# A change to a kernel

A Trainium2 kernel in Tile for eight cores. Each change is traced through the code before it is run; then its result is given, and at the end why.

## The inputs

From the reference program:

~~~python
D_MODEL = 1024
BATCH = 1
SEQ = 256
DEPTH = 2
N_RET_HEADS = 4
RET_QK_DIM = D_MODEL // N_RET_HEADS
RET_V_DIM = 2 * RET_QK_DIM
RET_QK_TOTAL = N_RET_HEADS * RET_QK_DIM
RET_V_TOTAL = N_RET_HEADS * RET_V_DIM
RET_IN_WIDTH = 2 * RET_QK_TOTAL + 2 * RET_V_TOTAL
RET_CHUNK = 128
ROPE_BASE = 10000.0
POOL_WINDOWS = (2, 4, 8, 16)
POOL_GROUPS = len(POOL_WINDOWS)
POOL_GROUP_WIDTH = D_MODEL // POOL_GROUPS
D_FF = ((8 * D_MODEL // 3 + 255) // 256) * 256
N_EXPERTS = 8
TOP_K = 2
D_FF_EXPERT = 7 * D_MODEL // 2
MOE_BLOCK = 256
N_MOD = 6
EPS = 1e-6
N_A = (DEPTH + 1) // 2
N_B = DEPTH // 2
kernel_name = 'hybrid_retention_pool_moe_adaln'
_drawn_inputs = setup_float32
def setup_float32(seed: int = 0) -> dict:
    key = jax.random.key(0)
    ks = jax.random.split(key, 24)
    f32 = jnp.float32
    nrm = lambda k, shape, s: jax.random.normal(k, shape, f32) * s
    D = D_MODEL
    return {
        'x': nrm(ks[0], (BATCH, SEQ, D), 1.0),
        'c': nrm(ks[1], (BATCH, D), 1.0),
        'ada_w': nrm(ks[2], (DEPTH, D, N_MOD * D), 0.5 * D ** -0.5),
        'ada_b': nrm(ks[3], (DEPTH, N_MOD * D), 0.01),
        'norm_gain': 1.0 + nrm(ks[4], (DEPTH, 2, D), 0.05),
        'ret_w_in': nrm(ks[5], (N_A, D, RET_IN_WIDTH), D ** -0.5),
        'ret_gn_gain': 1.0 + nrm(ks[6], (N_A, RET_V_TOTAL), 0.05),
        'ret_w_out': nrm(ks[7], (N_A, RET_V_TOTAL, D), RET_V_TOTAL ** -0.5),
        'ffn_w_gate': nrm(ks[8], (N_A, D, D_FF), D ** -0.5),
        'ffn_w_up': nrm(ks[9], (N_A, D, D_FF), D ** -0.5),
        'ffn_w_down': nrm(ks[10], (N_A, D_FF, D), D_FF ** -0.5),
        'pool_w': nrm(ks[11], (N_B, POOL_GROUPS, POOL_GROUP_WIDTH, POOL_GROUP_WIDTH), POOL_GROUP_WIDTH ** -0.5),
        'pool_b': nrm(ks[12], (N_B, POOL_GROUPS, POOL_GROUP_WIDTH), 0.01),
        'pool_scale': 1.0 + nrm(ks[13], (N_B, D), 0.1),
        'moe_router': nrm(ks[14], (N_B, D, N_EXPERTS), D ** -0.5),
        'moe_w_gate': nrm(ks[15], (N_B, N_EXPERTS, D, D_FF_EXPERT), D ** -0.5),
        'moe_w_up': nrm(ks[16], (N_B, N_EXPERTS, D, D_FF_EXPERT), D ** -0.5),
        'moe_w_down': nrm(ks[17], (N_B, N_EXPERTS, D_FF_EXPERT, D), D_FF_EXPERT ** -0.5),
        'final_norm_gain': 1.0 + nrm(ks[18], (D,), 0.05),
    }
def setup_float32(seed=0):
    import zlib
    import numpy as np
    out = dict(_drawn_inputs(seed))
    spreads = {}
    factors = {'ada_b': 3.062, 'ret_gn_gain': 5.315, 'pool_b': 23.048, 'pool_scale': 2.676}
    for name, (base, spread) in spreads.items():
        noise = np.random.default_rng([zlib.crc32(name.encode()), seed]).standard_normal(out[name].shape)
        drawn = base * np.exp(spread * noise) if base else spread * noise
        out[name] = __import__('jax').numpy.asarray(drawn.astype(out[name].dtype))
    for name, factor in factors.items():
        out[name] = (out[name] * factor).astype(out[name].dtype)
    return out
def setup_inputs():
    return {k: jnp.asarray(v).astype(jnp.bfloat16) for k, v in setup_float32(0).items()}
~~~

## The kernel

This version passes the check below.

~~~python
import numpy as np
import ml_dtypes
import concourse.bass as bass
from concourse import mybir
A8 = ("core_a", "core_b", "hbm")
BF = mybir.dt.bfloat16
F32 = mybir.dt.float32
ALU = mybir.AluOpType
ACT = mybir.ActivationFunctionType
AX = mybir.AxisListType
G8 = [list(range(8))]
EPS = 1e-6
def input_shard_spec():
    return {
        "ret_gn_gain": (None, A8),
        "ret_w_out": (None, A8, None),
        "ffn_w_gate": (None, None, A8),
        "ffn_w_up": (None, None, A8),
        "ffn_w_down": (None, A8, None),
        "pool_w": (None, ("core_a", "core_b"), None, "hbm"),
        "pool_b": (None, ("core_a", "core_b"), "hbm"),
        "pool_scale": (None, A8),
        "moe_router": (None, A8, None),
        "moe_w_gate": (None, A8, None, None),
        "moe_w_up": (None, A8, None, None),
        "moe_w_down": (None, A8, None, None),
    }
def _consts():
    bf = ml_dtypes.bfloat16
    half = 128
    inv = 10000.0 ** (-np.arange(half, dtype=np.float64) / half)
    ang = inv[:, None] * np.arange(256)[None, :]
    cs = np.concatenate([np.cos(ang), np.cos(ang), np.sin(ang), np.sin(ang)], axis=1)
    ident = np.eye(128)
    lstrict = np.triu(np.ones((128, 128)), 1)
    iota = np.tile(np.arange(128)[None, :], (128, 1))
    zsel = np.zeros((128, 240))
    for p in range(128):
        zsel[p, 112 + 4 * (p % 16)] = 1.0
    x3sel = np.zeros((128, 2, 64))
    for r in range(8):
        for a in range(16):
            x3sel[r * 16 + a, r % 2, a * 4 + r // 2] = 1.0
    x3w = np.zeros((128, 2, 192))
    x3w[:, :, 64:128] = x3sel
    qsum = np.zeros((128, 128))
    for p in range(128):
        for q in range(128):
            if p // 4 == q // 4:
                qsum[p, q] = 1.0
    shared_a = np.concatenate([ident], axis=1)
    shared_b = cs
    shared_c = np.concatenate([lstrict, iota, zsel, x3w.reshape(128, 384), qsum], axis=1)
    t = np.arange(256)
    dec = np.zeros((4, 128, 2, 256))
    band = np.zeros((4, 128, 2, 256))
    for h in range(4):
        lg = np.log1p(-(2.0 ** (-5.0 - h)))
        w = (2, 4, 8, 16)[h]
        for j in range(256):
            d = np.where(t >= j, np.exp(lg * np.maximum(t - j, 0)), 0.0) / 16.0
            dec[h, j % 128, j // 128] = d
            b = np.where((t >= j) & (t - j < w), 1.0 / np.minimum(t + 1.0, w), 0.0)
            b[j] -= 1.0
            band[h, j % 128, j // 128] = b
    oh = np.zeros((8, 128, 8))
    for k in range(8):
        oh[k, :, k] = 1.0
    f = lambda a: np.ascontiguousarray(a.astype(bf))
    return dict(a=f(shared_a), b=f(shared_b), c=f(shared_c), dec=f(dec), band=f(band),
                oh=np.ascontiguousarray(oh.astype(np.float32)))
def kernel(tc, ins, outs):
    E = mybir.EngineType
    with tc.manual_schedule(engines={E.PE, E.Activation, E.DVE, E.Pool, E.SP}):
        _kernel(tc, ins, outs)
def _kernel(tc, ins, outs):
    nc = tc.nc
    C = _consts()
    T = {k: nc.inline_tensor(v, name="cst_" + k) for k, v in C.items()}
    SYNC = mybir.DependencyInfo(mybir.DependencyClass.Sync, mybir.DependencyReason.DATA)
    with (tc.sbuf_pool(name="main", bufs=1) as P, tc.sbuf_pool(name="wts", bufs=18) as W,
          tc.psum_pool(name="ps", bufs=7) as PS):
        def blk():
            return W.tile([128, 4096], BF, tag="w8", name="w8")
        def bank(dtype=F32):
            return PS.tile([128, 512 if dtype == F32 else 1024], dtype, tag="b", name="bk")
        def mm(out, l, r, start, stop):
            nc.tensor.matmul(out, lhsT=l, rhs=r, start=start, stop=stop)
        def tl(shape, dt, name, tag=None, bufs=None):
            if tag is None:
                return P.tile(shape, dt, name=name)
            return P.tile(shape, dt, tag=tag, bufs=bufs, name=name)
        def t1(shape, dt, name):
            return tl(shape, dt, name, "t1", 10)
        def t2(shape, dt, name):
            return tl(shape, dt, name, "t2", 4)
        def th(shape, dt, name):
            return tl(shape, dt, name, "thb", 6)
        V, A, G = nc.vector, nc.scalar, nc.gpsimd
        c8 = tl([8, 128], BF, "c8")
        A.dma_start(out=c8[:], in_=ins["c"].rearrange("o (a f) -> (o a) f", a=8))
        ident = tl([128, 128], BF, "ident")
        A.dma_start(out=ident[:], in_=T["a"][:, :])
        rows = tl([128, 128], BF, "rows")
        G.dma_start(out=rows[0:96], in_=ins["ada_b"].rearrange("l (m f) -> (l m) f", f=128))
        G.dma_start(out=rows[96:128], in_=ins["norm_gain"].rearrange("l j (s f) -> (l j s) f", f=128))
        stream = []
        def sload(out, in_):
            i = nc.sync.dma_start(out=out, in_=in_)
            n = len(stream)
            depth = 3 if n < 68 else 5
            if n >= depth:
                tc.add_manual_dep(i.ins, stream[n - depth].ins.name, SYNC, reason="stream depth")
            stream.append(i)
            return i
        def part_(t, o, n, **kw):
            v = t[:, o:o + n]
            return v.rearrange("p (a f) -> p a f", **kw) if kw else v
        def kload(dst, src, pieces):
            n = dst.shape[1]
            st = n // pieces
            for i in range(pieces):
                sload(dst[:, i * st:(i + 1) * st], src[:, i * st:(i + 1) * st])
        adv = [ins["ada_w"][l].rearrange("(kc p) f -> p kc f", p=128) for l in range(2)]
        BX = blk()
        xf = part_(BX, 0, 2048, a=2)
        xsrc = ins["x"][0].rearrange("(c p) f -> p c f", p=128)
        kload(xf, xsrc, 2)
        pid = nc.sync.partition_id()
        hid = nc.sync.snap(pid // 2)
        B0 = blk()
        aA = part_(B0, 0, 2048, a=8)
        kload(aA, adv[0][:, :, bass.ds(pid * 256, 256)], 2)
        win = ins["ret_w_in"][0].rearrange("(kc p) f -> p kc f", p=128)
        B1 = blk()
        wq, wk = part_(B1, 0, 2048, a=8), part_(B1, 2048, 2048, a=8)
        kload(wq, win[:, :, bass.ds(hid * 256, 256)], 2)
        kload(wk, win[:, :, bass.ds(hid * 256 + 1024, 256)], 2)
        cs = part_(B0, 2048, 1024, a=4)
        sload(cs, T["b"].rearrange("p (a f) -> p a f", a=4))
        B2 = blk()
        wvg = part_(B2, 0, 4096, a=8)
        for i in range(2):
            sload(wvg[:, i * 4:i * 4 + 4, 0:256], win[:, i * 4:i * 4 + 4, bass.ds(pid * 256 + 2048, 256)])
            sload(wvg[:, i * 4:i * 4 + 4, 256:512], win[:, i * 4:i * 4 + 4, bass.ds(pid * 256 + 4096, 256)])
        dec = part_(B0, 3072, 512, a=2)
        sload(dec, T["dec"][bass.ds(hid, 1)].rearrange("o p c f -> (o p) c f"))
        xin = tl([128, 2, 128], BF, "xin")
        BB = blk()
        aB = part_(BB, 0, 4096, a=8)
        kload(aB, adv[0][:, :, bass.ds(pid * 512 + 2048, 512)], 4)
        B3 = blk()
        wo = part_(B3, 0, 2048, a=2)
        kload(wo, ins["ret_w_out"][0].rearrange("(c p) f -> p c f", p=128), 2)
        sload(xin[:], xsrc[:, :, bass.ds(pid * 128, 128)])
        BC, BD = blk(), blk()
        aC = part_(BC, 0, 4096, a=8)
        kload(aC, adv[1][:, :, bass.ds(pid * 768, 512)], 4)
        aD = part_(BD, 0, 2048, a=8)
        kload(aD, adv[1][:, :, bass.ds(pid * 768 + 512, 256)], 2)
        B4, B5, B6 = blk(), blk(), blk()
        fg = part_(B4, 0, 2816, a=8)
        kload(fg, ins["ffn_w_gate"][0].rearrange("(kc p) f -> p kc f", p=128), 2)
        fu = part_(B5, 0, 2816, a=8)
        kload(fu, ins["ffn_w_up"][0].rearrange("(kc p) f -> p kc f", p=128), 2)
        fd = part_(B6, 0, 3072, a=3)
        kload(fd[:, 0:2], ins["ffn_w_down"][0, 0:256].rearrange("(c p) f -> p c f", p=128), 2)
        sload(fd[0:96, 2], ins["ffn_w_down"][0, 256:352])
        pw = tl([128, 2, 128], BF, "pw")
        sload(pw[:], ins["pool_w"][0, 0].rearrange("(c p) f -> p c f", p=128))
        band = tl([128, 2, 256], BF, "band")
        sload(band[:], T["band"][bass.ds(hid, 1)].rearrange("o p c f -> (o p) c f"))
        rw = tl([128, 8], BF, "rw")
        sload(rw[:], ins["moe_router"][0])
        cc_ = tl([128, 1008], BF, "cc_")
        sload(cc_[:], T["c"][:, :])
        lstrict, iota = cc_[:, 0:128], cc_[:, 128:256]
        zsel, qsum = cc_[:, 256:496], cc_[:, 880:1008]
        x3w = cc_[:, 496:880].rearrange("p (h f) -> p h f", h=2)
        qsf = tl([128, 128], F32, "qsf")
        WG = ins["moe_w_gate"][0, 0].rearrange("(kc p) f -> p kc f", p=128)
        WU = ins["moe_w_up"][0, 0].rearrange("(kc p) f -> p kc f", p=128)
        WD = ins["moe_w_down"][0, 0].rearrange("(b p) f -> p b f", p=128)
        NG = 7
        moe_w = []
        def load_moe(g):
            tg, tu, td = (part_(blk(), 0, 4096, a=a) for a in (8, 8, 4))
            kload(tg, WG[:, :, g * 512:g * 512 + 512], 4)
            kload(tu, WU[:, :, g * 512:g * 512 + 512], 4)
            kload(td, WD[:, g * 4:g * 4 + 4, :], 4)
            moe_w.append((tg, tu, td))
        for g in range(2):
            load_moe(g)
        rows2 = tl([4, 128], BF, "rows2")
        G.dma_start(out=rows2[0:2], in_=ins["ret_gn_gain"].rearrange("o (b f) -> (o b) f", b=2))
        G.dma_start(out=rows2[2:3], in_=ins["pool_b"].rearrange("o g f -> (o g) f"))
        G.dma_start(out=rows2[3:4], in_=ins["pool_scale"][:, :])
        zz = tl([128, 512], BF, "zz")
        V.memset(zz[:], 0.0)
        ones = tl([128, 128], BF, "ones")
        V.memset(ones[:], 1.0)
        epst = tl([128, 1], F32, "epst")
        V.memset(epst[:], EPS)
        dmy = tl([128, 1], F32, "dmy")
        pidv = V.partition_id()
        slot0 = V.snap((pidv // 2) * 2)
        pidt = nc.tensor.partition_id()
        slotp = nc.tensor.snap((pidt // 2) * 2)
        wm = PS.tile([128, 512], F32, tag="wm", bufs=1, name="wm")
        def warm(n):
            for _ in range(n):
                mm(wm[:], zz[:, 0:128], zz[:], True, True)
        def table(f):
            A.activation(dmy[:], epst[:], f)
        def exchange(items, sems=1):
            outs_ = [it[0] for it in items]
            with tc.collective(replica_groups=G8, shared_outs=outs_, sems=sems) as cc:
                tot = [0] * sems
                dst = [[] for _ in range(sems)]
                for it in items:
                    d, s_, kind, pat = it[:4]
                    k = it[4] if len(it) > 4 else 0
                    tot[k] += cc.remote_dma_broadcast_einops(d, s_, remote_sem=cc.sems[k], **{kind: pat})
                    dst[k].append(d)
                for k in range(sems):
                    cc.wait_inc(cc.sems[k], tot[k], acquire=dst[k])
        table(ACT.Silu)
        cact = tl([8, 128], BF, "cact")
        A.activation(cact[:], c8[:], ACT.Silu)
        table(ACT.Sqrt)
        warm(3)
        tp = bank(BF)
        nc.tensor.transpose(tp[:, 0:8], cact[:], ident[0:8, 0:8])
        ccol = tl([128, 8], BF, "ccol")
        V.tensor_copy(out=ccol[:], in_=tp[:, 0:8])
        tp2 = bank(BF)
        nc.tensor.transpose(tp2[:, 0:128], rows[:], ident[:])
        cols = tl([128, 132], F32, "cols")
        V.tensor_copy(out=cols[:, 0:128], in_=tp2[:, 0:128])
        warm(3)
        mods = tl([128, 12, 8], F32, "mods")
        modf = mods[:].rearrange("p m s -> p (m s)")
        own = tl([128, 12], F32, "own")
        def mod_mm(ws, name):
            pm = bank()
            i = 0
            for w in ws:
                for b in range(w.shape[2] // 128):
                    for kc in range(8):
                        mm(pm[:, i:i + 1], w[:, kc, b * 128:b * 128 + 128], ccol[:, kc:kc + 1], kc == 0, kc == 7)
                    i += 1
            t = tl([128, i], F32, name)
            V.tensor_copy(out=t[:], in_=pm[:, 0:i])
            r = tl([128, 8, i], F32, name + "r")
            return t, r
        def mod_finish(r, c0, n):
            V.tensor_add(out=modf[:, c0:c0 + 8 * n], in0=r[:].rearrange("p r j -> p (r j)"), in1=cols[:, c0:c0 + 8 * n])
            m0, m1 = c0 // 8, c0 // 8 + n
            V.tensor_copy(out=own[:, m0:m1], in_=mods[:, m0:m1, bass.ds(pidv, 1)].rearrange("p m o -> p (m o)"))
        def acol(l, m, gi, name):
            a = tl([128, 8], F32, name)
            V.scalar_tensor_tensor(out=a[:], in0=mods[:, l * 6 + m], scalar=1.0,
                                   in1=cols[:, 96 + gi * 8:104 + gi * 8], op0=ALU.add, op1=ALU.mult)
            return a
        def pick(a, name):
            o = tl([128, 1], F32, name)
            V.tensor_copy(out=o[:], in_=a[:, bass.ds(pidv, 1)])
            return o
        ssq = tl([128, 2], F32, "ssq")
        sqx = tl([128, 2, 1024], BF, "sqx", "hn", 1)
        ssh = tl([128, 2], F32, "ssh")
        A.activation(sqx[:, 0, 0:512], xf[:, 0, 0:512], ACT.Square, accum_out=ssq[:, 0:1])
        V.scalar_tensor_tensor(out=sqx[:, 0, 512:1024], in0=xf[:, 0, 512:1024], scalar=1.0, in1=xf[:, 0, 512:1024], op0=ALU.mult, op1=ALU.mult,
                               accum_out=ssh[:, 0:1])
        A.activation(sqx[:, 1, 0:512], xf[:, 1, 0:512], ACT.Square, accum_out=ssq[:, 1:2])
        V.scalar_tensor_tensor(out=sqx[:, 1, 512:1024], in0=xf[:, 1, 512:1024], scalar=1.0, in1=xf[:, 1, 512:1024], op0=ALU.mult, op1=ALU.mult,
                               accum_out=ssh[:, 1:2])
        V.tensor_add(out=ssq[:], in0=ssq[:], in1=ssh[:])
        sdx = tl([128, 2], F32, "sdx")
        A.activation(sdx[:], ssq[:], ACT.Sqrt, bias=epst[:], scale=1.0 / 1024)
        rsx = tl([128, 2], F32, "rsx")
        V.reciprocal(out=rsx[:], in_=sdx[:])
        for c in range(2):
            V.tensor_scalar(out=xf[:, c], in0=xf[:, c], scalar1=rsx[:, c:c + 1], scalar2=None, op0=ALU.mult)
        mA, mAr = mod_mm([aA], "mA")
        exchange([(mAr[:], mA[:], "repeat", "R p f -> S p R f")])
        tps = [bank(BF) for _ in range(4)]
        for c in range(2):
            for kc in range(8):
                nc.tensor.transpose(tps[kc % 4][:, (kc // 4) * 256 + c * 128:(kc // 4) * 256 + c * 128 + 128], xf[:, c, kc * 128:kc * 128 + 128], ident[:])
        warm(3)
        mod_finish(mAr, 0, 2)
        a1 = acol(0, 1, 0, "a1")
        hn = tl([128, 8, 256], BF, "hn1", "hn", 1)
        for kc in range(8):
            src = tps[kc % 4][:, (kc // 4) * 256:(kc // 4) * 256 + 256]
            if kc % 2 == 0:
                V.tensor_scalar(out=hn[:, kc], in0=src, scalar1=a1[:, kc:kc + 1], scalar2=modf[:, kc:kc + 1], op0=ALU.mult, op1=ALU.add)
            else:
                A.activation(hn[:, kc], src, ACT.Identity, scale=a1[:, kc:kc + 1], bias=modf[:, kc:kc + 1])
        table(ACT.Silu)
        bq, bk_, bv0, bv1 = bank(), bank(), bank(), bank()
        qk = t2([128, 2, 2, 256], BF, "qk")
        m1 = t2([128, 2, 2, 256], BF, "m1")
        m2 = t2([128, 2, 2, 256], BF, "m2")
        rq = t2([128, 2, 2, 256], BF, "rq")
        for z, (bb, w) in enumerate(((bq, wq), (bk_, wk))):
            for b in range(2):
                for kc in range(8):
                    mm(bb[:, b * 256:b * 256 + 256], w[:, kc, b * 128:b * 128 + 128], hn[:, kc, :], kc == 0, kc == 7)
            A.copy(out=qk[:, z].rearrange("p a f -> p (a f)"), in_=bb[:])
            V.tensor_mul(out=m1[:, z], in0=qk[:, z], in1=cs[:, 0:2])
            V.tensor_mul(out=m2[:, z], in0=qk[:, z], in1=cs[:, 2:4])
            V.tensor_sub(out=rq[:, z, 0], in0=m1[:, z, 0], in1=m2[:, z, 1])
            V.tensor_add(out=rq[:, z, 1], in0=m2[:, z, 0], in1=m1[:, z, 1])
        vs = t1([128, 2, 256], BF, "vs")
        sg = t1([128, 2, 256], BF, "sg")
        pt = tl([128, 384], BF, "pt")
        for c, bb in enumerate((bv0, bv1)):
            for kc in range(8):
                mm(bb[:], hn[:, kc, c * 128:c * 128 + 128], wvg[:, kc, :], kc == 0, kc == 7)
            V.tensor_copy(out=vs[:, c], in_=bb[:, 0:256])
            A.activation(sg[:, c], bb[:, 256:512], ACT.Silu)
            if c == 0:
                bs = bank()
                for d in range(2):
                    mm(bs[:, 0:256], rq[:, 1, d, 0:128], rq[:, 0, d, :], d == 0, d == 1)
                for d in range(2):
                    mm(bs[:, 256:384], rq[:, 1, d, 128:256], rq[:, 0, d, 128:256], d == 0, d == 1)
                V.tensor_mul(out=pt[:, 0:256], in0=bs[:, 0:256], in1=dec[:, 0])
                V.tensor_mul(out=pt[:, 256:384], in0=bs[:, 256:384], in1=dec[:, 1, 128:256])
        bo = [bank(), bank()]
        mm(bo[0][:, 0:256], pt[:, 0:128], vs[:, 0, :], True, True)
        mm(bo[1][:, 0:256], pt[:, 128:256], vs[:, 0, :], True, False)
        mm(bo[1][:, 0:256], pt[:, 256:384], vs[:, 1, :], False, True)
        gst = tl([128, 4], F32, "gst")
        osq = t1([128, 2, 256], BF, "osq")
        for c in range(2):
            V.tensor_reduce(out=gst[:, c:c + 1], in_=bo[c][:, 0:256], axis=AX.X, op=ALU.add)
        for c in range(2):
            A.activation(osq[:, c], bo[c][:, 0:256], ACT.Square, accum_out=gst[:, 2 + c:3 + c])
        table(ACT.Sqrt)
        gsr = tl([128, 8, 4], F32, "gsr")
        mB, mBr = mod_mm([aB], "mB")
        exchange([(gsr[:], gst[:], "repeat", "R p f -> S p R f"),
                  (mBr[:], mB[:], "repeat", "R p f -> S p R f", 1)], sems=2)
        tpx = bank(BF)
        nc.tensor.transpose(tpx[:, 0:4], rows2[:], ident[0:4, 0:4])
        V.tensor_copy(out=cols[:, 128:132], in_=tpx[:, 0:4])
        tp3 = bank(BF)
        for c in range(2):
            nc.tensor.transpose(tp3[:, c * 128:c * 128 + 128], xin[:, c, :], ident[:])
        x0 = tl([128, 256], F32, "x0", "x", 3)
        V.tensor_copy(out=x0[:], in_=tp3[:, 0:256])
        warm(9)
        gsu = tl([128, 4], F32, "gsu")
        V.tensor_add(out=gsu[:], in0=gsr[:, bass.ds(slot0, 1), :].rearrange("p o f -> p (o f)"),
                     in1=gsr[:, bass.ds(slot0 + 1, 1), :].rearrange("p o f -> p (o f)"))
        gm2 = tl([128, 2], F32, "gm2")
        V.scalar_tensor_tensor(out=gm2[:], in0=gsu[:, 0:2], scalar=1.0 / 512 / 512, in1=gsu[:, 0:2], op0=ALU.mult, op1=ALU.mult)
        gva = tl([128, 2], F32, "gva")
        V.scalar_tensor_tensor(out=gva[:], in0=gsu[:, 2:4], scalar=1.0 / 512, in1=gm2[:], op0=ALU.mult, op1=ALU.subtract)
        V.tensor_scalar(out=gva[:], in0=gva[:], scalar1=0.0, scalar2=None, op0=ALU.max)
        gsd = tl([128, 2], F32, "gsd")
        A.activation(gsd[:], gva[:], ACT.Sqrt, bias=epst[:])
        grs = tl([128, 2], F32, "grs")
        V.reciprocal(out=grs[:], in_=gsd[:])
        gnb = tl([128, 2], F32, "gnb")
        V.scalar_tensor_tensor(out=gnb[:], in0=gsu[:, 0:2], scalar=-1.0 / 512, in1=grs[:], op0=ALU.mult, op1=ALU.mult)
        on = t1([128, 2, 256], BF, "on")
        yt = t1([128, 2, 256], BF, "yt")
        y = t1([128, 2, 256], BF, "y")
        A.activation(on[:, 1], bo[1][:, 0:256], ACT.Identity, scale=grs[:, 1:2], bias=gnb[:, 1:2])
        V.tensor_scalar(out=on[:, 0], in0=bo[0][:, 0:256], scalar1=grs[:, 0:1], scalar2=gnb[:, 0:1], op0=ALU.mult, op1=ALU.add)
        by_ = [bank(BF), bank(BF)]
        for c in range(2):
            V.tensor_mul(out=yt[:, c], in0=on[:, c], in1=sg[:, c])
            for b in range(2):
                nc.tensor.transpose(by_[b][:, c * 128:c * 128 + 128], yt[:, c, b * 128:b * 128 + 128], ident[:])
        V.tensor_scalar(out=y[:, 0], in0=by_[0][:, 0:256], scalar1=cols[:, 128:129], scalar2=None, op0=ALU.mult)
        A.activation(y[:, 1], by_[1][:, 0:256], ACT.Copy, scale=cols[:, 129:130])
        mod_finish(mBr, 16, 4)
        a2 = acol(0, 4, 1, "a2")
        a2o = pick(a2, "a2o")
        x0a = t1([128, 256], F32, "x0a")
        V.tensor_scalar(out=x0a[:], in0=x0[:], scalar1=a2o[:], scalar2=None, op0=ALU.mult)
        ga2 = tl([128, 1], F32, "ga2")
        V.tensor_mul(out=ga2[:], in0=own[:, 2:3], in1=a2o[:])
        ub1 = tl([128, 258], BF, "ub1")
        V.tensor_copy(out=ub1[:, 256:258], in_=own[:, 3:4].broadcast_to([128, 2]))
        def proj_rs(chunks, tag, extra=[], sems=1, mid=None):
            part = tl([128, 8, 256], BF, "pa" + tag, "part", 1)
            rec = tl([128, 8, 256], BF, "re" + tag, "rec", 1)
            for b in range(8):
                bb = bank()
                for i, (l, r) in enumerate(chunks):
                    mm(bb[:, 0:256], l[:, b * 128:b * 128 + 128], r, i == 0, i == len(chunks) - 1)
                if b % 2 == 0:
                    V.tensor_copy(out=part[:, b], in_=bb[:, 0:256])
                else:
                    A.copy(out=part[:, b], in_=bb[:, 0:256])
            exchange([(rec[:], part[:], "rearrange", "R p S f -> S p R f")] + extra, sems=sems)
            if mid:
                mid()
            bb = bank()
            for r in range(8):
                mm(bb[:, 0:256], ident[:], rec[:, r, :], r == 0, r == 7)
            return bb
        FB = ((0, 128), (128, 128), (256, 96))
        mm1 = {}
        def mid_o():
            mm1["t"] = mod_mm([aC, aD], "mC")
            warm(3)
        bb = proj_rs([(wo[:, 0], y[:, 0]), (wo[:, 1], y[:, 1])], "o", mid=mid_o)
        mC, mCr = mm1["t"]
        def residual_send(bb, g, ga, xo, xa, ub, w, tag, extra=[]):
            xn = tl([128, 256], F32, "x" + tag, "x", 3)
            V.scalar_tensor_tensor(out=xn[:], in0=bb[:, 0:256], scalar=g, in1=xo[:], op0=ALU.mult, op1=ALU.add)
            V.scalar_tensor_tensor(out=ub[:, 0:256], in0=bb[:, 0:256], scalar=ga, in1=xa[:], op0=ALU.mult, op1=ALU.add)
            sq = th([128, 256], BF, "sq" + tag)
            A.activation(sq[:], xn[:], ACT.Square)
            ps = bank()
            for c in range(2):
                mm(ps[:, c:c + 1], sq[:, c * 128:c * 128 + 128], ones[:, 0:1], True, True)
            ss = tl([128, 2], F32, "ss" + tag)
            V.tensor_copy(out=ss[:], in_=ps[:, 0:2])
            ur = tl([128, 8, w], BF, "ur" + tag, "ur", 1)
            sr = tl([128, 8, 2], F32, "sr" + tag)
            exchange([(ur[:], ub[:], "repeat", "R p f -> S p R f"),
                      (sr[:], ss[:], "repeat", "R p f -> S p R f", 1)] + extra, sems=2 + len(extra))
            return xn, ur, sr
        def rstd_cols(sr, tag):
            sm = tl([128, 2], F32, "sm" + tag)
            V.tensor_reduce(out=sm[:], in_=sr[:].rearrange("p r f -> p f r"), axis=AX.X, op=ALU.add)
            sd = tl([128, 2], F32, "sd" + tag)
            A.activation(sd[:], sm[:], ACT.Sqrt, bias=epst[:], scale=1.0 / 1024)
            rs = tl([128, 2], F32, "rs" + tag)
            V.reciprocal(out=rs[:], in_=sd[:])
            return rs
        def row_bc(cols_, n, out, eng):
            bb = bank()
            for i in range(n):
                dg = th([128, 128], BF, "dg")
                V.tensor_scalar(out=dg[:], in0=ident[:], scalar1=cols_[:, i:i + 1], scalar2=None, op0=ALU.mult)
                mm(bb[:, i * 128:i * 128 + 128], ones[:], dg[:], True, True)
            eng(out=out, in_=bb[:, 0:n * 128])
        x1, ur, sr = residual_send(bb, own[:, 2:3], ga2[:], x0, x0a, ub1, 258, "1",
                                   [(mCr[:], mC[:], "repeat", "R p f -> S p R f", 2)])
        warm(5)
        rs2 = rstd_cols(sr, "n2")
        rsb = t1([128, 256], F32, "rsb")
        act = tl([128, 3, 256], BF, "fact")
        fb = tl([128, 3, 2], F32, "fb")
        for b, (f0, fn) in enumerate(FB):
            bgt, but = bank(), bank()
            for kc in range(8):
                mm(bgt[0:fn, 0:257], fg[:, kc, f0:f0 + fn], ur[:, kc, 0:257], kc == 0, kc == 7)
            if b == 0:
                row_bc(rs2, 2, rsb[:], A.copy)
                table(ACT.Silu)
            V.tensor_copy(out=fb[0:fn, b, 0:1], in_=bgt[0:fn, 256:257])
            tg_ = t1([128, 256], F32, "tg_")
            V.tensor_mul(out=tg_[0:fn], in0=bgt[0:fn, 0:256], in1=rsb[0:fn])
            sl_ = t1([128, 256], F32, "sl_")
            A.activation(sl_[0:fn], tg_[0:fn], ACT.Silu, bias=fb[0:fn, b, 0:1])
            for kc in range(8):
                mm(but[0:fn, 0:257], fu[:, kc, f0:f0 + fn], ur[:, kc, 0:257], kc == 0, kc == 7)
            V.tensor_copy(out=fb[0:fn, b, 1:2], in_=but[0:fn, 256:257])
            tu_ = t1([128, 256], F32, "tu_")
            V.tensor_mul(out=tu_[0:fn], in0=but[0:fn, 0:256], in1=rsb[0:fn])
            V.scalar_tensor_tensor(out=act[0:fn, b], in0=tu_[0:fn], scalar=fb[0:fn, b, 1:2], in1=sl_[0:fn], op0=ALU.add, op1=ALU.mult)
        table(ACT.Sqrt)
        warm(1)
        st3 = {}
        stt = tl([128, 26], F32, "stt")
        def mid_f():
            mod_finish(mCr, 48, 6)
            a3 = acol(1, 1, 2, "a3")
            a4 = acol(1, 4, 3, "a4")
            a3o, a4o = pick(a3, "a3o"), pick(a4, "a4o")
            xa = t1([128, 256], F32, "x1a")
            V.tensor_scalar(out=xa[:], in0=x1[:], scalar1=a3o[:], scalar2=None, op0=ALU.mult)
            ga = tl([128, 1], F32, "ga3")
            V.tensor_mul(out=ga[:], in0=own[:, 5:6], in1=a3o[:])
            gs = tl([128, 1], F32, "gs")
            V.tensor_mul(out=gs[:], in0=own[:, 8:9], in1=cols[:, 131:132])
            gb = tl([128, 1], F32, "gb")
            V.tensor_mul(out=gb[:], in0=gs[:], in1=cols[:, 130:131])
            rwf = tl([128, 8], F32, "rwf")
            V.tensor_scalar(out=rwf[:], in0=rw[:], scalar1=a4o[:], scalar2=None, op0=ALU.mult)
            rws = tl([128, 8], F32, "rws")
            V.tensor_copy(out=rws[:], in_=rw[:])
            identf = tl([128, 128], F32, "identf")
            V.tensor_copy(out=identf[:], in_=ident[:])
            shb = th([128, 128], F32, "shb") if False else tl([128, 128], F32, "shb")
            V.tensor_copy(out=shb[:], in_=own[:, 9:10].broadcast_to([128, 128]))
            a4r = tl([128, 128], F32, "a4r")
            row_bc(a4o, 1, a4r[:], A.copy)
            gsr_ = tl([128, 128], F32, "gsr_")
            row_bc(gs, 1, gsr_[:], A.copy)
            for c in range(2):
                V.tensor_mul(out=pw[:, c], in0=pw[:, c], in1=gsr_[:])
            bsh = bank()
            mm(bsh[:, 0:8], shb[:], rws[:], True, True)
            V.tensor_copy(out=stt[:, 18:26], in_=bsh[:, 0:8])
            st3.update(a4o=a4o, xa=xa, ga=ga, gb=gb, rwf=rwf, rws=rws, identf=identf, shb=shb, a4r=a4r)
            warm(3)
        bb = proj_rs([(fd[:, 0], act[:, 0]), (fd[:, 1], act[:, 1]), (fd[0:96, 2], act[0:96, 2])], "f", mid=mid_f)
        ub2 = tl([128, 256], BF, "ub2")
        x2, ur, sr = residual_send(bb, own[:, 5:6], st3["ga"][:], x1, st3["xa"], ub2, 256, "2")
        x2b = t1([128, 256], F32, "x2b")
        V.tensor_scalar(out=x2b[:], in0=x2[:], scalar1=st3["gb"][:], scalar2=None, op0=ALU.add)
        bxt = bank()
        for c in range(2):
            mm(bxt[:, c * 128:c * 128 + 128], x2b[:, c * 128:c * 128 + 128], st3["identf"][:], True, True)
        x2t = t1([128, 256], F32, "x2t")
        A.copy(out=x2t[:], in_=bxt[:, 0:256])
        warm(2)
        bz = bank()
        for c in range(2):
            for kc in range(2):
                mm(bz[:, c * 128:c * 128 + 128], ur[:, bass.ds(slotp + kc, 1), c * 128:c * 128 + 128].rearrange("p o f -> p (o f)"),
                   pw[:, kc, :], kc == 0, kc == 1)
        rs3 = rstd_cols(sr, "n3")
        zt = th([128, 256], BF, "zt")
        V.tensor_scalar(out=zt[:, 0:128], in0=bz[:, 0:128], scalar1=rs3[:, 0:1], scalar2=None, op0=ALU.mult)
        A.activation(zt[:, 128:256], bz[:, 128:256], ACT.Copy, scale=rs3[:, 1:2])
        bf_ = bank()
        mm(bf_[:, 0:128], zt[:, 0:128], band[:, 0, 0:128], True, True)
        mm(bf_[:, 128:256], zt[:, 0:128], band[:, 0, 128:256], True, False)
        mm(bf_[:, 128:256], zt[:, 128:256], band[:, 1, 128:256], False, True)
        bt_ = bank()
        mm(bt_[:, 0:128], band[:, 0, 0:128], zt[:, 0:128], True, True)
        mm(bt_[:, 128:256], band[:, 0, 128:256], zt[:, 0:128], True, False)
        mm(bt_[:, 128:256], band[:, 1, 128:256], zt[:, 128:256], False, True)
        x3 = tl([128, 256], F32, "x3", "x", 3)
        V.tensor_add(out=x3[:], in0=bf_[:, 0:256], in1=x2b[:])
        x3t = t1([128, 2, 128], F32, "x3t")
        V.tensor_add(out=x3t[:].rearrange("p c f -> p (c f)"), in0=bt_[:, 0:256], in1=x2t[:])
        sq4 = th([128, 2, 128], BF, "sq4")
        for c in range(2):
            A.activation(sq4[:, c], x3t[:, c], ACT.Square, accum_out=stt[:, 16 + c:17 + c])
        bl = bank()
        for c in range(2):
            mm(bl[:, c * 8:c * 8 + 8], x3[:, c * 128:c * 128 + 128], st3["rwf"][:], True, True)
        utx = t1([128, 4, 128], BF, "utx")
        for c in range(2):
            V.tensor_mul(out=utx[:, c], in0=x3t[:, c], in1=st3["a4r"][:])
        V.tensor_copy(out=stt[:, 0:16], in_=bl[:, 0:16])
        V.tensor_copy(out=utx[:, 2:4], in_=x3t[:])
        str_ = tl([128, 8, 26], F32, "str_")
        h4 = tl([128, 8, 2, 128], BF, "h4", "hn", 1)
        xr = tl([128, 2, 128], BF, "xr")
        exchange([(str_[:], stt[:], "repeat", "R p f -> S p R f", 0),
                  (h4[:], utx[:, 0:2], "repeat", "R p c f -> S p R c f", 1)]
                 + [(xr[:, c], utx[:, 2 + c], "rearrange", "R (S a) f -> S (R a) f", 2) for c in range(2)], sems=3)
        for g in range(2, 6):
            load_moe(g)
        g2bc = tl([128, 1024], F32, "g2bc", "ur", 1)
        for hh in range(2):
            row_bc(mods[:, 11, hh * 4:hh * 4 + 4], 4, g2bc[:, hh * 512:hh * 512 + 512], A.copy)
        warm(3)
        sm = tl([128, 26], F32, "sm4")
        V.tensor_reduce(out=sm[:], in_=str_[:].rearrange("p r f -> p f r"), axis=AX.X, op=ALU.add)
        sd4 = tl([128, 2], F32, "sd4")
        A.activation(sd4[:], sm[:, 16:18], ACT.Sqrt, bias=epst[:], scale=1.0 / 1024)
        table(ACT.Silu)
        rs4 = tl([128, 2], F32, "rs4")
        V.reciprocal(out=rs4[:], in_=sd4[:])
        lg = tl([128, 2, 8], F32, "lg")
        mx = tl([128, 2, 8], F32, "mx")
        for c in range(2):
            V.scalar_tensor_tensor(out=lg[:, c], in0=sm[:, c * 8:c * 8 + 8], scalar=rs4[:, c:c + 1], in1=sm[:, 18:26],
                                   op0=ALU.mult, op1=ALU.add)
        for c in range(2):
            V.max(out=mx[:, c], in_=lg[:, c])
        le = lg[:, :, bass.ds(pidv, 1)].rearrange("p c o -> p (c o)")
        maskb = tl([128, 2], BF, "maskb")
        V.tensor_tensor(out=maskb[:], in0=le, in1=mx[:, :, 1], op=ALU.is_ge)
        bp_ = bank()
        mm(bp_[:, 0:1], lstrict, maskb[:, 0:1], True, True)
        mm(bp_[:, 1:2], lstrict, maskb[:, 1:2], True, False)
        mm(bp_[:, 1:2], ones[:], maskb[:, 0:1], False, True)
        posm = tl([128, 2], F32, "posm")
        big = tl([128, 2], F32, "big")
        V.tensor_scalar(out=big[:], in0=maskb[:], scalar1=-1000.0, scalar2=1000.0, op0=ALU.mult, op1=ALU.add)
        V.tensor_add(out=posm[:], in0=bp_[:, 0:2], in1=big[:])
        Gr = th([128, 2, 128], BF, "Gr")
        for c in range(2):
            V.tensor_scalar(out=Gr[:, c], in0=iota, scalar1=posm[:, c:c + 1], scalar2=rs4[:, c:c + 1],
                            op0=ALU.is_equal, op1=ALU.mult)
        warm(4)
        bh = [bank(), bank()]
        he = tl([128, 8, 128], BF, "he")
        for r in range(8):
            src = bh[r % 2][:, (r // 2) * 128:(r // 2) * 128 + 128]
            for c in range(2):
                mm(src, h4[:, r, c, :], Gr[:, c], c == 0, c == 1)
        for r in range(8):
            src = bh[r % 2][:, (r // 2) * 128:(r // 2) * 128 + 128]
            if r % 2 == 0:
                V.tensor_scalar(out=he[:, r], in0=src, scalar1=mods[:, 9, r:r + 1], scalar2=None, op0=ALU.add)
            else:
                A.activation(he[:, r], src, ACT.Identity, bias=mods[:, 9, r:r + 1])
        df = tl([128, 2], F32, "df")
        V.tensor_sub(out=df[:], in0=mx[:, :, 0], in1=mx[:, :, 1])
        tnh = tl([128, 2], F32, "tnh")
        A.activation(tnh[:], df[:], ACT.Tanh, scale=0.5)
        ist = tl([128, 2], F32, "ist")
        V.tensor_tensor(out=ist[:], in0=le, in1=mx[:, :, 0], op=ALU.is_ge)
        V.tensor_scalar(out=ist[:], in0=ist[:], scalar1=1.0, scalar2=-0.5, op0=ALU.mult, op1=ALU.add)
        gt = tl([128, 2], F32, "gt")
        V.tensor_mul(out=gt[:], in0=ist[:], in1=tnh[:])
        V.tensor_scalar(out=gt[:], in0=gt[:], scalar1=0.5, scalar2=None, op0=ALU.add)
        Gg = th([128, 2, 128], BF, "Gg")
        for c in range(2):
            V.tensor_scalar(out=Gg[:, c], in0=iota, scalar1=posm[:, c:c + 1], scalar2=gt[:, c:c + 1],
                            op0=ALU.is_equal, op1=ALU.mult)
        by0, by1 = bank(), bank()
        acs = []
        GT = tl([128, 2, 128], BF, "GT")
        fgb = t1([128, 256], BF, "fgb")
        def down(g):
            ac, td = acs[g], moe_w[g][2]
            for b in range(4):
                st_, sp_ = (g == 0 and b == 0), (g == NG - 1 and b == 3)
                mm(by0[:], ac[:, b * 128:b * 128 + 128], td[:, b, 0:512], st_, sp_)
                mm(by1[:], ac[:, b * 128:b * 128 + 128], td[:, b, 512:1024], st_, sp_)
        for g in range(NG):
            tg, tu, td = moe_w[g]
            bgt, but = bank(), bank()
            for bb, w in ((bgt, tg), (but, tu)):
                for b in range(4):
                    for kc in range(8):
                        mm(bb[:, b * 128:b * 128 + 128], w[:, kc, b * 128:b * 128 + 128], he[:, kc], kc == 0, kc == 7)
            sl = t2([128, 512], F32, "sl")
            A.activation(sl[:], bgt[:], ACT.Silu)
            ac = tl([128, 512], BF, "ac", "ac", 3)
            V.tensor_mul(out=ac[:], in0=sl[:], in1=but[:])
            acs.append(ac)
            if g > 0:
                down(g - 1)
            if g == 0:
                load_moe(6)
            if g == 1:
                btg = bank(BF)
                for c in range(2):
                    nc.tensor.transpose(btg[:, c * 128:c * 128 + 128], Gg[:, c], ident[:])
                V.tensor_copy(out=GT[:].rearrange("p c f -> p (c f)"), in_=btg[:, 0:256])
            if g == 2:
                V.tensor_copy(out=qsf[:], in_=qsum)
                G.dma_start(out=fgb[:], in_=ins["final_norm_gain"].rearrange("(o q f) -> o q f", o=1, q=4).broadcast_to([32, 4, 256]))
        ac, td = acs[NG - 1], moe_w[NG - 1][2]
        ys = t2([128, 1024], BF, "ys")
        for hh, byh in enumerate((by0, by1)):
            for b in range(4):
                mm(byh[:], ac[:, b * 128:b * 128 + 128], td[:, b, hh * 512:hh * 512 + 512], False, b == 3)
            V.tensor_mul(out=ys[:, hh * 512:hh * 512 + 512], in0=byh[:], in1=g2bc[:, hh * 512:hh * 512 + 512])
        table(ACT.Sqrt)
        bx = bank()
        mm(bx[:, 0:256], zz[:, 0:128], zz[:, 0:256], True, False)
        for c in range(2):
            for hf in range(2):
                o = 64 - c * 64
                mm(bx[:, hf * 128:hf * 128 + 128], x3w[:, hf, o:o + 128], xr[:, c, :], False, False)
        part = tl([128, 2, 1024], BF, "partm", "part", 1)
        rec = tl([128, 2, 1024], BF, "recm", "rec", 1)
        srec = []
        for hh in range(2):
            for c in range(2):
                srec.append((rec[:, c, hh * 512:hh * 512 + 512], part[:, c, hh * 512:hh * 512 + 512], "rearrange", "R (S a) f -> S (R a) f", hh))
                bb = bank()
                mm(bb[:], GT[:, c], ys[:, hh * 512:hh * 512 + 512], True, True)
                if c == 0:
                    A.copy(out=part[:, c, hh * 512:hh * 512 + 512], in_=bb[:])
                else:
                    V.tensor_copy(out=part[:, c, hh * 512:hh * 512 + 512], in_=bb[:])
        exchange(srec, sems=2)
        warm(4)
        for q in range(4):
            for c in range(2):
                o = 112 - (c * 64 + q)
                mm(bx[:, 0:256], zsel[:, o:o + 128], rec[:, c, q * 256:q * 256 + 256], False, c == 1 and q == 3)
        fsq = t1([128, 256], F32, "fsq")
        fss = tl([128, 1], F32, "fss")
        A.activation(fsq[:], bx[:, 0:256], ACT.Square, accum_out=fss[:])
        bf2 = bank()
        mm(bf2[:, 0:1], qsf[:], fss[:], True, True)
        fsd = tl([128, 1], F32, "fsd")
        A.activation(fsd[:], bf2[:, 0:1], ACT.Sqrt, bias=epst[:], scale=1.0 / 1024)
        frs = tl([128, 1], F32, "frs")
        V.reciprocal(out=frs[:], in_=fsd[:])
        fo = th([128, 256], BF, "fo")
        V.scalar_tensor_tensor(out=fo[:], in0=bx[:, 0:256], scalar=frs[:], in1=fgb[:], op0=ALU.mult, op1=ALU.mult)
        fr = tl([128, 8, 256], BF, "fr", "ur", 1)
        exchange([(fr[:], fo[:], "repeat", "R p f -> S p R f")])
        ov = outs[0][0].rearrange("(c r a) (q f) -> c (a q) r f", c=2, r=8, q=4)
        for c in range(2):
            eng = nc.sync if c == 0 else nc.scalar
            eng.dma_start(out=ov[c], in_=fr[c * 64:c * 64 + 64])
~~~

## The check

Each version is built for the chip and then run in the instruction-level simulator with its race detector on. The run must end, and the outputs must be finite and agree with the reference within bounds. A version can fail by a data race, a semaphore race, a deadlock, NaN or inf, wrong values, a read of memory that it has not written, or a refusal by the build. The simulator fills memory that was never written with NaN and refuses most reads of bytes that still belong to an earlier tile. Tile gives a tile its slot at its first write; tiles of one tag take their slots in the order in which the code first writes them, while other ready work may be reordered; a deadlock over slots is found when the kernel is built.

## Change 1, to the kernel above

~~~diff
--- before.py
+++ after.py
@@ -75,6 +75,7 @@
         _kernel(tc, ins, outs)
 def _kernel(tc, ins, outs):
     nc = tc.nc
+    E = mybir.EngineType
     C = _consts()
     T = {k: nc.inline_tensor(v, name="cst_" + k) for k, v in C.items()}
     SYNC = mybir.DependencyInfo(mybir.DependencyClass.Sync, mybir.DependencyReason.DATA)
@@ -591,7 +592,7 @@
                             op0=ALU.is_equal, op1=ALU.mult)
         warm(4)
         bh = [bank(), bank()]
-        he = tl([128, 8, 128], BF, "he")
+        he = tl([128, 8, 128], BF, "he", "he", 1)
         for r in range(8):
             src = bh[r % 2][:, (r // 2) * 128:(r // 2) * 128 + 128]
             for c in range(2):
@@ -602,6 +603,11 @@
                 V.tensor_scalar(out=he[:, r], in0=src, scalar1=mods[:, 9, r:r + 1], scalar2=None, op0=ALU.add)
             else:
                 A.activation(he[:, r], src, ACT.Identity, bias=mods[:, 9, r:r + 1])
+        mm(bp_[0:1, 2:3], maskb[:, 0:1], ones[:, 0:1], True, False)
+        mm(bp_[0:1, 2:3], maskb[:, 1:2], ones[:, 0:1], False, True)
+        cnt = tl([1, 1], mybir.dt.int32, "cnt")
+        V.tensor_copy(out=cnt[:], in_=bp_[0:1, 2:3])
+        cntv = nc.values_load(cnt[0:1, 0:1], engines=[E.PE, E.Activation, E.DVE, E.Pool], min_val=0, max_val=256)
         df = tl([128, 2], F32, "df")
         V.tensor_sub(out=df[:], in0=mx[:, :, 0], in1=mx[:, :, 1])
         tnh = tl([128, 2], F32, "tnh")
@@ -616,6 +622,54 @@
         for c in range(2):
             V.tensor_scalar(out=Gg[:, c], in0=iota, scalar1=posm[:, c:c + 1], scalar2=gt[:, c:c + 1],
                             op0=ALU.is_equal, op1=ALU.mult)
+        def overflow():
+            pos2 = tl([128, 2], F32, "pos2")
+            V.tensor_scalar(out=pos2[:], in0=posm[:], scalar1=-float(128), scalar2=None, op0=ALU.add)
+            G2 = th([128, 2, 128], BF, "G2")
+            for c in range(2):
+                V.tensor_scalar(out=G2[:, c], in0=iota, scalar1=pos2[:, c:c + 1], scalar2=rs4[:, c:c + 1],
+                                op0=ALU.is_equal, op1=ALU.mult)
+            he2 = tl([128, 8, 128], BF, "he2", "he", 1)
+            for r in range(8):
+                bb = bank()
+                for c in range(2):
+                    mm(bb[:, 0:128], h4[:, r, c, :], G2[:, c], c == 0, c == 1)
+                V.tensor_scalar(out=he2[:, r], in0=bb[:, 0:128], scalar1=mods[:, 9, r:r + 1], scalar2=None, op0=ALU.add)
+            G2g = th([128, 2, 128], BF, "G2g")
+            bb = bank(BF)
+            for c in range(2):
+                V.tensor_scalar(out=G2g[:, c], in0=iota, scalar1=pos2[:, c:c + 1], scalar2=gt[:, c:c + 1],
+                                op0=ALU.is_equal, op1=ALU.mult)
+                nc.tensor.transpose(bb[:, c * 128:c * 128 + 128], G2g[:, c], ident[:])
+            GT2 = tl([128, 2, 128], BF, "GT2")
+            V.tensor_copy(out=GT2[:].rearrange("p c f -> p (c f)"), in_=bb[:, 0:256])
+            o0, o1 = bank(), bank()
+            for g in range(NG):
+                tg, tu, td = (part_(blk(), 0, 4096, a=a) for a in (8, 8, 4))
+                G.dma_start(out=tg, in_=WG[:, :, g * 512:g * 512 + 512])
+                G.dma_start(out=tu, in_=WU[:, :, g * 512:g * 512 + 512])
+                G.dma_start(out=td, in_=WD[:, g * 4:g * 4 + 4, :])
+                bgt, but = bank(), bank()
+                for bb, w in ((bgt, tg), (but, tu)):
+                    for b in range(4):
+                        for kc in range(8):
+                            mm(bb[:, b * 128:b * 128 + 128], w[:, kc, b * 128:b * 128 + 128], he2[:, kc], kc == 0, kc == 7)
+                sl = t2([128, 512], F32, "sl2")
+                A.activation(sl[:], bgt[:], ACT.Silu)
+                ac = tl([128, 512], BF, "ac2", "ac", 3)
+                V.tensor_mul(out=ac[:], in0=sl[:], in1=but[:])
+                for b in range(4):
+                    mm(o0[:], ac[:, b * 128:b * 128 + 128], td[:, b, 0:512], g == 0 and b == 0, g == NG - 1 and b == 3)
+                    mm(o1[:], ac[:, b * 128:b * 128 + 128], td[:, b, 512:1024], g == 0 and b == 0, g == NG - 1 and b == 3)
+            ys2 = t2([128, 1024], BF, "ys2")
+            V.tensor_mul(out=ys2[:, 0:512], in0=o0[:], in1=g2bc[:, 0:512])
+            V.tensor_mul(out=ys2[:, 512:1024], in0=o1[:], in1=g2bc[:, 512:1024])
+            for hh in range(2):
+                for c in range(2):
+                    bb = bank()
+                    mm(bb[:], GT2[:, c], ys2[:, hh * 512:hh * 512 + 512], True, True)
+                    V.tensor_add(out=part[:, c, hh * 512:hh * 512 + 512], in0=part[:, c, hh * 512:hh * 512 + 512], in1=bb[:])
+            table(ACT.Sqrt)
         by0, by1 = bank(), bank()
         acs = []
         GT = tl([128, 2, 128], BF, "GT")
@@ -657,12 +711,6 @@
                 mm(byh[:], ac[:, b * 128:b * 128 + 128], td[:, b, hh * 512:hh * 512 + 512], False, b == 3)
             V.tensor_mul(out=ys[:, hh * 512:hh * 512 + 512], in0=byh[:], in1=g2bc[:, hh * 512:hh * 512 + 512])
         table(ACT.Sqrt)
-        bx = bank()
-        mm(bx[:, 0:256], zz[:, 0:128], zz[:, 0:256], True, False)
-        for c in range(2):
-            for hf in range(2):
-                o = 64 - c * 64
-                mm(bx[:, hf * 128:hf * 128 + 128], x3w[:, hf, o:o + 128], xr[:, c, :], False, False)
         part = tl([128, 2, 1024], BF, "partm", "part", 1)
         rec = tl([128, 2, 1024], BF, "recm", "rec", 1)
         srec = []
@@ -675,8 +723,16 @@
                     A.copy(out=part[:, c, hh * 512:hh * 512 + 512], in_=bb[:])
                 else:
                     V.tensor_copy(out=part[:, c, hh * 512:hh * 512 + 512], in_=bb[:])
+        with tc.If(cntv > 128, preferred_fallthrough_block=False):
+            overflow()
         exchange(srec, sems=2)
-        warm(4)
+        bx = bank()
+        mm(bx[:, 0:256], zz[:, 0:128], zz[:, 0:256], True, False)
+        for c in range(2):
+            for hf in range(2):
+                o = 64 - c * 64
+                mm(bx[:, hf * 128:hf * 128 + 128], x3w[:, hf, o:o + 128], xr[:, c, :], False, False)
+        warm(2)
         for q in range(4):
             for c in range(2):
                 o = 112 - (c * 64 + q)
~~~

### Trace

1. The hunks, in order.
 - `E = mybir.EngineType` is defined inside `_kernel`.
 - `he` moves to tag "he", bufs 1.
 - Two matmuls go into `bp_[0:1, 2:3]`. `cnt` (int32 [1,1]) follows, then `values_load` on PE, Activation, DVE and Pool.
 - `overflow()` is defined. It has new tiles pos2 and GT2, plus tiles in tags thb, he, b, w8, t2 and ac, and it updates `part`.
 - The `bx` block leaves its place before `part`.
 - `tc.If(cntv > 128, ...)` calls `overflow()` before the exchange. `bx` is rebuilt after the exchange, and `warm(4)` becomes `warm(2)`.

2. `E`: was it visible in `_kernel` before? It was local to `kernel`. The new line defines it ahead of `engines=[E.PE, ...]`. Closed.

3. Count matmul. `mm(bp_[0:1, 2:3], maskb[:, 0:1], ones[:, 0:1], True, False)` has K=128, M=1, N=1, with both operands bf16 in SBUF. The second matmul adds chunk 1. The result is the number of tokens of this core's expert, at most 256, which is exact in fp32.

4. Does the new start flag harm columns 0 and 1 of `bp_`? The Trainium skill's PSUM page says the first matmul of a group clears the written-bits of the whole bank in the quadrants it touches, but not the data. Group 1:2 ended with `mm(bp_[:, 1:2], ones[:], maskb[:, 0:1], False, True)`, so no open group loses its sum. The only reader of columns 0:2 is `V.tensor_add(out=posm[:], in0=bp_[:, 0:2], ...)`, which precedes it in the code. It is a DVE read of the same bank as the PE write, and Tile's bank tracking serializes that pair. Gr needs posm and bh needs Gr, so the PE has already run matmuls that depend on posm before it reaches the count. Closed.

5. `V.tensor_copy(out=cnt[:], in_=bp_[0:1, 2:3])` reads one written element and writes int32 to SBUF. It is a legal DVE read of PSUM with a converting write. The value is an integer, so rounding does not matter. Every element that `values_load` reads is written by this copy, and cnt has its own name and no later writer. Four engines load it, and the data dependency on the tile orders them. The bounds 0..256 hold.

6. Does holding `bp_` longer starve tag "b" (7 slots)? First writes run bp_, bh[0], bh[1], then bgt and but for g=0, bgt and but for g=1, and by0 and by1 in `down(0)`. `bp_` is freed by the cnt copy, which depends only on maskb and the PE. That PE work stands before g=0. Nothing awaits a later instruction. Closed.

7. PSUM in the middle and at the end of the main loop. At g=3 the live banks are by0, by1, and bgt/but of g=3, with those of g=2 draining; that makes 6. At g=1 btg joins after by0 and by1, and it takes a bank already released. The changed code removes `bx` from before the `bb` banks, so pressure there falls. Closed.

8. Is the If path taken? The passing kernel has only `iota` 0..127, so positions at 128 and above contribute nothing to the output. It agrees with the reference on the same data. That makes counts above 128 unlikely, since about 64 per expert is the mean (512/8). The body must still build and must be right if taken.

9. The engines inside the body. `G.dma_start` is Pool, `A.activation` is ACT, `V.*` is DVE, and matmul and transpose are PE. There is no `nc.sync` or `sload`, so SP needs no branch register. The four engines match the `engines=` list. Closed.

10. Body PSUM. o0 and o1 are first written by the g=0 down matmuls, after bgt and but. At most o0, o1, bgt, but and the next pair are live, which is 6 of 7. by0 and by1 are finished by the `ys` multiplies. Closing: `ac` drains bgt and but before the o0 matmuls.

11. Body slots.
 - w8: 21 new tiles over 18 slots. Every main-loop tile's last reader stands before the If, and the body's group g is read by the PE before group g+6 needs its slot.
 - "he": he2 waits for the g=6 gate/up matmuls, which precede it.
 - "ac": 3 slots, each consumed in its own iteration.
 - t2: sl2 ×7 and ys2 over 4 slots. `ys` was last read by the `GT` matmuls, earlier.
 - thb: Gr and Gg are finished. `fo` comes after.
 - t1: no new use, so `fgb` keeps its slot.
No cycle.

12. Body arithmetic. `pos2 = posm - 128` maps positions 128..255 to 0..127. Positions below 128 become negative and match no iota. Masked tokens sit at 1000 or more, less 128, and also match none. he2 adds `mods[:, 9, r:r + 1]` as the main path does. GT2 comes from G2g with `gt`. `part` is added to after all four copies have written it: `V.tensor_add(out=part..., in0=part..., in1=bb[:])`, with one PSUM input. `part` is a closure name assigned before the call. Closed.

13. Operands: `bank(BF)` with a bf16 transpose output is legal. The G.dma_start loads read bf16 into bf16. g2bc is still live: its tag "ur" is next taken by `fr`, which is written only in the final exchange. h4 holds tag "hn", which has no later tile. Closed.

14. SBUF space, as tiles padded to 32 bytes.
 - w8: 18 × 8192 = 147456.
 - Main, from c8 to own: 8256. mods pieces, a1 and the ssq group: 640, giving 8896. hn 4096, t1 10240, t2 8192, thb 3072: 34496. pt, gst, gsr: 35424. x 3072 and the group-norm smalls 192 and 96: 38784. ub1 544, part and rec 8192, ur 4128: 51648. ss/sr and rstd smalls 384, fact and fb 1568, stt 128: 53728. mid_f smalls 288 and four 512s: 56064. ub2, str_, xr 1856: 57920. Router tiles 416: 58336. he 2048, df to gt 128, ac 3072, GT 512, final smalls 96: 64192.
 - New: cnt 32, pos2 32, GT2 512, giving 64768.
The total is 212224 bytes. The skill's SBUF page gives about 208 KiB usable. It fits with about 600 bytes to spare.

15. Exchange after the If. Could a peer wait on a core that waits back? The If contains no remote traffic, so each core passes it alone and then sends. `rec` is still filled only by `exchange(srec, sems=2)`, and its earlier tile in tag "rec" was read in the FFN. The send reads `part`, so it is ordered after either path's last write. The waits with `acquire=dst[k]` and their counts are unchanged. Closed.

16. Moved `bx`. The zero matmul has start True over 128 × 256, then four accumulate from xr, then eight from rec, with stop at c=1, q=3. This is the same chain in the same order. xr was acquired in the earlier exchange, has one buffer and no later writer. The skipped `warm` calls write only `wm`. Between the first `bx` matmul and the last, no other start goes to that bank, because `wm` is a separate one. Closed.

17. ACT tables: `table(ACT.Sqrt)` stands before the If and again at the body's end, so both paths reach the final Sqrt alike. How `tc.If` reconciles semaphores on the untaken path is Tile's work and is not printed.

18. Weighing. No fault was found. The riskiest new access is the If body's claim on shared slots and on `part`, closed by the main loop's last readers standing before `with tc.If(...)` and by `exchange(srec, sems=2)` following it. The narrow SBUF margin and the branch under the manual schedule are the remaining uncertainties. The forecast is a pass.

Verdict before the run: it passes the check (chance of passing: 82 in 100).

### Result

The version passed the check.

## Why change 1 passed

A near version deadlocked:

~~~text
concourse.bass_interp.DeadlockException: Deadlock detected!
Tile bk_1691 (needed by I-1684, BassTileConditionalBlock from kernel.py::732) is waiting for a slot of tag 'b' of pool 'ps' (bufs=7); only 1 of that tag's slots is held (by bk_1664), but this control-flow block can't start until as many are free as its body uses.
If the tiles on a line above must be live at the same time, raise bufs= for their tag or give some of them another tag.
Core 0, ins I-2337, InstRemoteDMABroadcastHostgenTriggerAnt from kernel.py::218 deadlocked waiting for instruction I-1684, BassTileConditionalBlock from kernel.py::732 to start in instruction I-2337
[cut]
~~~

From that version to this one:

~~~diff
--- before.py
+++ after.py
@@ -712,10 +712,4 @@
             V.tensor_mul(out=ys[:, hh * 512:hh * 512 + 512], in0=byh[:], in1=g2bc[:, hh * 512:hh * 512 + 512])
         table(ACT.Sqrt)
-        bx = bank()
-        mm(bx[:, 0:256], zz[:, 0:128], zz[:, 0:256], True, False)
-        for c in range(2):
-            for hf in range(2):
-                o = 64 - c * 64
-                mm(bx[:, hf * 128:hf * 128 + 128], x3w[:, hf, o:o + 128], xr[:, c, :], False, False)
         part = tl([128, 2, 1024], BF, "partm", "part", 1)
         rec = tl([128, 2, 1024], BF, "recm", "rec", 1)
@@ -733,5 +727,11 @@
             overflow()
         exchange(srec, sems=2)
-        warm(4)
+        bx = bank()
+        mm(bx[:, 0:256], zz[:, 0:128], zz[:, 0:256], True, False)
+        for c in range(2):
+            for hf in range(2):
+                o = 64 - c * 64
+                mm(bx[:, hf * 128:hf * 128 + 128], x3w[:, hf, o:o + 128], xr[:, c, :], False, False)
+        warm(2)
         for q in range(4):
             for c in range(2):
~~~

The easiest place to break was the bank budget around `with tc.If(cntv > 128, preferred_fallthrough_block=False):`. The rule comes from the message: the control-flow block "can't start until as many are free as its body uses". The pool has `bufs=7` for tag "b". The near version held one slot, by bk_1664, and the block still could not start, so its demand exceeds the six left: seven. The body's many sequential `bank()` calls fit that figure.

bk_1664 is likely `bx`. The near version wrote `mm(bx[:, 0:256], zz[:, 0:128], zz[:, 0:256], True, False)` before the If and added to it after the exchange, with `zsel` and `rec`. `rec` is filled by `exchange(srec, sems=2)`, which sends `part`, and the body updates `part`. So `bx` needed the exchange, the broadcast I-2337 waited for block I-1684, and the block waited for `bx`.

Here `bx = bank()` and its opening matmuls stand after `exchange(srec, sems=2)`. Every earlier bank has its last reader before the If: `by0` and `by1` end at the `ys` multiplies, and each `bb` at its copy into `part`. All seven slots can come free. The accumulation chain keeps its order. No run shows the count above 128 being reached.

On a chip. No chip run of this version is shown, and a pass in the simulator leaves that open.

The trace in hindsight. The outcome was right, but the reason only partly. Step 18 came nearest, with the body's claim on shared slots closed by last readers standing before the If. Step 10 is false as the body's demand: "which is 6 of 7". That counts live tiles. With six needed, one held bank would still have let the block start, yet the near version deadlocked, so the need is seven. Step 7 says of the moved `bx` only that "pressure there falls", and step 16 checked its order; neither saw that a bank held across the If closes a cycle. Step 14's sum recounts to 212224 bytes, about 600 under about 212,800. The pass settles the narrow space doubt and, for the build and the path that ran, the branch doubt of step 17.

To carry over. When a Tile conditional block is added, check that, for a tag the body uses in full, no tile that the body does not itself use stays live across it, especially a PSUM accumulator whose last input depends on the block.
